# A change to a kernel

A Trainium2 kernel in raw Bass. Each change is traced through the code before it is run; then its result is given, and at the end why.

## The inputs

From the reference program:

~~~python
D_MODEL = 1024
BATCH = 1
SEQ = 1024
DEPTH = 2
DEC_BATCH = 8
DEC_SEQ = 8
PAST_LEN = 512
PAGE_SIZE = 128
N_MIXERS = 2
N_GDN = (DEPTH + 1) // 2
N_NSA = DEPTH // 2
GDN_HEADS = 8
GDN_DK = 128
GDN_DV = 128
GDN_CONV = 4
GDN_CHUNK = 64
GDN_QKV = GDN_HEADS * (2 * GDN_DK + GDN_DV)
GDN_IN = GDN_QKV + GDN_HEADS * GDN_DV + 2 * GDN_HEADS
NSA_HEADS = 16
NSA_KV_GROUPS = 2
NSA_HPG = NSA_HEADS // NSA_KV_GROUPS
NSA_DH = 64
NSA_KV_DIM = NSA_KV_GROUPS * NSA_DH
CMP_LEN = 32
CMP_STRIDE = 16
CMP_HID = 256
SEL_BLOCK = 64
SEL_TOP = 16
WINDOW = 512
Q_BLOCK = 128
NSA_IN = NSA_HEADS * NSA_DH + 6 * NSA_KV_DIM + 3 * NSA_HEADS
D_FF = ((-(-8 * D_MODEL // 3) + 255) // 256) * 256
RMS_EPS = 1e-6
L2_EPS = 1e-6
NEG_BIG = -1e30
kernel_name = 'hybrid_gdn_nsa_decoder_step'
~~~

The reference program's inputs, by name, type and shape:

~~~text
x_prompt: float32 [1, 1024, 1024]
x_sample: float32 [8, 8, 1024]
cache_nsa_kv: float32 [1, 40, 128, 4, 2, 64]
cache_nsa_win: float32 [1, 8, 512, 2, 2, 64]
state_gdn: float32 [1, 8, 8, 128, 128]
state_gdn_conv: float32 [1, 8, 3, 3072]
page_table: int32 [8, 4]
norm1_w: float32 [2, 1024]
norm2_w: float32 [2, 1024]
final_norm_w: float32 [1024]
gdn_w_in: float32 [1, 1024, 4112]
gdn_conv_w: float32 [1, 4, 3072]
gdn_A_log: float32 [1, 8]
gdn_dt_bias: float32 [1, 8]
gdn_norm_w: float32 [1, 128]
gdn_w_out: float32 [1, 1024, 1024]
nsa_w_in: float32 [1, 1024, 1840]
nsa_pe_k: float32 [1, 32, 64]
nsa_pe_v: float32 [1, 32, 64]
nsa_cmp_w1_k: float32 [1, 2048, 256]
nsa_cmp_w2_k: float32 [1, 256, 64]
nsa_cmp_w1_v: float32 [1, 2048, 256]
nsa_cmp_w2_v: float32 [1, 256, 64]
nsa_w_out: float32 [1, 1024, 1024]
ffn_w_in: float32 [2, 1024, 5632]
ffn_w_out: float32 [2, 2816, 1024]
~~~

## The kernel

This version passes the check below. Parts that the changes do not touch are left out, as marked.

~~~python
from contextlib import ExitStack
import numpy as np
import concourse.bass as bass
from concourse import mybir
F32 = mybir.dt.float32
I32 = mybir.dt.int32
ALU = mybir.AluOpType
ACT = mybir.ActivationFunctionType
AX = mybir.AxisListType
ds = bass.ds
P = 128
D = 1024
KD = D // P
TP = 1024
NB, TS = 8, 8
NS = NB * TS
NT = TP + NS
HG = 8
# ... lines 19 to 21 left out
DFF = 2816
KF = DFF // P
NH = 16
DH = 64
NPG = 4
NPHYS = 40
NCMP = 63
# ... lines 29 to 31 left out
CH = [(0, 363), (363, 363), (726, 362)]
CONST = {}
def const_table():
    cols = []
    def add(name, a):
# ... lines 37 to 66 left out
    add("s_new_add", np.where(k8 <= t, 0, NEG))
    add("s_far_add", np.where(k8 >= t, 0, NEG))
    add("eps", np.full((P, 1), EPS))
    add("eps_dk", np.full((P, 1), EPS * P))
    add("one", np.ones((P, 1)))
    return np.concatenate(cols, 1)
const_table()
NCONST = sum(w for _, w in CONST.values())
class Core:
    pass
def open_core(nc, ctx, io):
    c = Core()
# ... lines 79 to 84 stand in the diff
    c.xT = sb("xT", KD * NT)[:, :].rearrange("p (k t) -> p k t", k=KD)
    c.xn = sb("xn", KD * NT)[:, :].rearrange("p (k t) -> p k t", k=KD)
    c.xTf = c.xT.rearrange("p k t -> p (k t)")
    c.xnf = c.xn.rearrange("p k t -> p (k t)")
    c.normw = sb("normw", P)[:, :]
    c.convw = sb("convw", 96)[:, :]
    c.W = 32900
    c.work = sb("work", c.W)
    c.tail = c.W - 24 * 24 - 24 * 27 - 54 * HG
# ... lines 94 to 99 left out
    c.at = 0
    return c
def const(c, name):
    o, w = CONST[name]
    return c.ct[:, o:o + w]
def take(c, cols):
    a = c.work[:, c.at:c.at + cols]
    c.at += cols
    assert c.at <= c.W, c.at
    return a
def bank(c, b, n=1):
    return c.ps[:, 512 * b:512 * (b + n)]
def proj_acc(c, first):
    return [bank(c, first + b)[:, 0:n] for b, (_, n) in enumerate(CH)]
def proj_psum(c, slot):
    o = 1536 * slot
    return [c.ps[:, o + 512 * b:o + 512 * b + n] for b, (_, n) in enumerate(CH)]
def proj_parts(c, first):
    o = 512 * first
    two = c.ps[:, o:o + 1024].rearrange("p (b n) -> p b n", b=2)[:, :, 0:CH[1][1]]
    return [(0, CH[2][0], two), (CH[2][0], CH[2][1], c.ps[:, o + 1024:o + 1024 + CH[2][1]])]
def like(a, acc):
    return a if len(acc.shape) == 2 else a.rearrange("p (b n) -> p b n", b=2)
def sems(nc, ctx, c, *names):
    c.n += 1
    new = [nc.alloc_semaphore(f"{n}_{c.n}") for n in names]
    c.open_sems += new
# ... lines 127 to 135 stand in the diff
    rows = take(c, 9 * D).rearrange("p (t d) -> p t d", t=9)
    cv = take(c, QKV)
    vec = take(c, 4 * P)
    with ExitStack() as ctx:
        ld, ldc, tr, ev, zero, cpy = sems(nc, ctx, c, "loaded", "consts_loaded", "turned", "evacuated", "zeroed", "zero2")
        with nc.Block() as block:
            @block.sync
            def _(sp):
                sp.dma_start(c.ct[:, :], io["consts"]).then_inc(ldc, 16)
                sp.dma_start(rows[:, 0:8, :], io["x_prompt"][0].rearrange("(t p) d -> p t d", p=P)).then_inc(ld, 16)
                sp.dma_start(rows[0:NS, 8, :], io["x_sample"].rearrange("b t d -> (b t) d")).then_inc(ld, 16)
# ... lines 147 to 155 left out
            def _(pool):
                pool.memset(vec[:, :], 0.0).then_inc(zero, 1)
# ... lines 158 to 162 left out
            def _(pe):
                pe.wait_ge(ldc, 16)
                pe.wait_ge(ld, 9 * 16)
                for n, (src, dst) in enumerate(jobs):
                    if n >= 8:
                        pe.wait_ge(ev, n - 7)
                    r = src.shape[0]
                    pe.transpose(bank(c, n % 8)[:, 0:r], src, const(c, "ident")[0:r, 0:r]).then_inc(tr, 1)
            @block.vector
            def _(dve):
                for n, (src, dst) in enumerate(jobs):
                    dve.wait_ge(tr, n + 1)
                    w = dst.shape[1]
                    dve.tensor_copy(dst, bank(c, n % 8)[:, 0:w]).then_inc(ev, 1)
def norm_stage(c, which, out, base):
    nc = c.nc
    c.at = base
    sq = take(c, 2 * NT).rearrange("p (s t) -> p s t", s=2)
    rt = take(c, NT)
    with ExitStack() as ctx:
        sqr, ss, root, inv, done = sems(nc, ctx, c, "squared", "summed", "rooted", "inverted", "normed")
        acc = proj_psum(c, 0)
        with nc.Block() as block:
            @block.scalar
            def _(act):
                for k in range(KD):
                    if k >= 2:
                        act.wait_ge(ss, k - 1)
                    act.activation(sq[:, k % 2, :], c.xT[:, k, :], ACT.Square).then_inc(sqr, 1)
                act.wait_ge(ss, KD)
                for (o, w), a in zip(CH, acc):
                    act.activation(rt[:, o:o + w], a, ACT.Sqrt, bias=const(c, "eps"), scale=1.0 / D).then_inc(root, 1)
            @block.tensor
            def _(pe):
                for k in range(KD):
                    pe.wait_ge(sqr, k + 1)
                    for n, ((o, w), a) in enumerate(zip(CH, acc)):
                        mm = pe.matmul(a, const(c, "ones"), sq[:, k % 2, o:o + w], start=(k == 0), stop=(k == KD - 1))
                    mm.then_inc(ss, 1)
            @block.vector
            def _(dve):
                dve.wait_ge(root, 3)
                dve.reciprocal(rt[:, :], rt[:, :]).then_inc(inv, 1)
                dve.wait_ge(inv, 1)
                for k in range(KD):
                    dve.scalar_tensor_tensor(out=out[:, k, :], in0=c.xT[:, k, :], scalar=c.normw[:, which * 8 + k:which * 8 + k + 1],
                                             in1=rt[:, :], op0=ALU.mult, op1=ALU.mult).then_inc(done, 1)
def mm_tile(pe, dst, w, rhs, nk):
    for (o, n), a in zip(CH, dst):
# ... lines 212 to 280 stand in the diff
                        o = (i + 1) * (2 * P) + j * P
                        sp.dma_start(wb[2 * j], w_in[:, :, ds(o, P)]).then_inc(gw[j], 16)
# ... lines 283 to 298 stand in the diff
                        act.wait_ge(gmm, i * 2 + j + 1)
                        act.wait_ge(prod, i * 4 + 2 * j + 1)
                        for o, n, acc in proj_parts(c, 0):
# ... lines 302 to 307 stand in the diff
                        dve.wait_ge(umm, i * 2 + j + 1)
                        dve.wait_ge(silu, i * 4 + 2 * j + 3)
# ... lines 310 to 318 stand in the diff
    nc, io = c.nc, c.io
    c.at = 0
    wba = take(c, KD * 16).rearrange("p (k f) -> p k f", k=KD)
    row = take(c, 16)
    ba = take(c, 144)
    t1, t2, t3 = take(c, 72), take(c, 72), take(c, 72)
    rb = take(c, 16)
    gs, tot = take(c, 72), take(c, 72)
    par = c.par.rearrange("p (h q c) -> p q c h", h=HG, q=6)
# ... lines 328 to 330 left out
    with ExitStack() as ctx:
        ld, z, pm, step, a1, pg = sems(nc, ctx, c, "gate_inputs", "zeroed", "products", "vector_step", "scalar_step", "sums")
        with nc.Block() as block:
            @block.sync
            def _(sp):
                sp.dma_start(wba, io["gdn_w_in"][0].rearrange("(k p) f -> p k f", p=P)[:, :, 4096:4112]).then_inc(ld, 16)
                sp.dma_start(row[0:1, 0:8], io["gdn_dt_bias"]).then_inc(ld, 16)
                sp.dma_start(row[0:1, 8:16], io["gdn_A_log"]).then_inc(ld, 16)
            @block.gpsimd
            def _(pool):
                pool.memset(ba, 0.0).then_inc(z, 1)
                pool.memset(gs, 0.0).then_inc(z, 1)
                pool.memset(tot, 0.0).then_inc(z, 1)
# ... lines 344 to 359 left out
            def _(act):
                act.wait_ge(step, 4)
                act.activation(par[:, BETA], ba3[:, :, 0:8], ACT.Sigmoid).then_inc(a1, 1)
                act.activation(rb[:, 8:16], rb[:, 8:16], ACT.Exp).then_inc(a1, 1)
                act.activation(t2, t2, ACT.Exp, scale=-1.0).then_inc(a1, 1)
                act.wait_ge(a1, 3)
                act.activation(t2, t2, ACT.Ln, bias=const(c, "one")).then_inc(a1, 1)
                act.wait_ge(step, 11)
                act.activation(par[:, TAIL], v(gs), ACT.Exp).then_inc(a1, 1)
                act.activation(par[:, ETOT], v(tot), ACT.Exp).then_inc(a1, 1)
# ... lines 370 to 422 left out
    return next(FILL[k] for k in (step, step[:2], step[0], None) if k in FILL)
def step_of(count):
    done = 0
# ... lines 426 to 430 left out
def gdn_stage(c):
    nc, io = c.nc, c.io
    c.at = 0
    w = [take(c, KD * P).rearrange("p (k f) -> p k f", k=KD) for _ in range(4)]
    yT = take(c, HG * NT)
    qT, kT, vT, zT = [take(c, NT) for _ in range(4)]
    nxt = [take(c, NT) for _ in range(4)]
    cin = take(c, 3 + TP + NB * (3 + TS))
    sq = take(c, NT)
# ... lines 440 to 448 left out
    st = [st0, st1]
    w_in = io["gdn_w_in"][0].rearrange("(k p) f -> p k f", p=P)
# ... lines 451 to 472 left out
    class Turn:
        def __init__(self, parts, more):
            self.left = sorted(parts, key=lambda e: e[0]) if more else []
        def before(self, *step):
            while self.left and step_of(self.left[0][0]) <= STEPS.index(step):
                self.left.pop(0)[1]()
    with ExitStack() as ctx:
        names = ["parked", "states_loaded", "states_stored", "state_out"] + [f"w{j}_loaded" for j in range(4)]
        (parked, s0l, sns, sto, *wl) = sems(nc, ctx, c, *names)
        (pj, hist, raw, conv, sil, sqd, ssd, rooted, nconv, kq, vz, lnd) = sems(
            nc, ctx, c, "tile_projected", "history_set", "tile_copied", "conv_done", "activated",
            "squared", "summed", "root_ready", "conv_rows_kept", "key_query_ready", "gate_ready", "log_taken")
# ... lines 485 to 492 left out
        with nc.Block() as block:
# ... lines 494 to 800 left out
            def _(dve):
# ... lines 802 to 805 left out
                def conv_tap(n, j, t, settle, first=False):
# ... lines 807 to 818 left out
                    ins = dve.scalar_tensor_tensor(out=ys, in0=sview(cin, t, TS), scalar=tap, in1=ys, op0=ALU.mult, op1=ALU.add)
# ... lines 820 to 823 left out
                def normed(n, j):
                    dve.wait_ge(rooted, n * 2 + 2)
                    dve.tensor_tensor((qT, kT)[j], nxt[j], rq[j], ALU.mult).then_inc(kq, 1)
                def head(i, more):
# ... lines 828 to 840 left out
                    for gi, g in enumerate(GROUPS):
# ... lines 842 to 846 left out
                        for k in range(g["n"]):
                            gc = par(GCUM, g["c0"] + k, g["r"])
                            dve.tensor_scalar(blk(e1, g, k), ps(C, g, k), gc, 0.0, ALU.subtract, ALU.max)
                            ins = dve.tensor_scalar(blk(e2, g, k), ps(C, g, k), gc, 0.0, ALU.subtract, ALU.min)
# ... lines 851 to 913 left out
                    for b in range(NB):
                        ins = dve.scalar_tensor_tensor(out=sn[:, b * P:(b + 1) * P], in0=s0[:, b * P:(b + 1) * P], scalar=eb[:, b:b + 1],
# ... lines 916 to 941 left out
            def _(pool):
# ... lines 943 to 955 left out
                def head(i, more):
                    turn = Turn([(T_END[j], lambda j=j: conv_edges(i + 1, j, False)) for j in range(3)], more)
                    for gi, g in enumerate(GROUPS):
                        turn.before("p3", gi)
                        pool.wait_ge(v3, i * 3 + gi + 1)
                        for l, s in enumerate(g["lv"]):
# ... lines 962 to 964 left out
                            pool.tensor_tensor(grp(ml, g), grp(lt, g), mask(f"mt{s}", g), ALU.mult).then_inc(mlr, 1)
                        if gi == 1:
                            for k in range(NC):
                                if k:
                                    turn.before("kS", k)
                                turn.before("u", k)
                                turn.before("dS", k)
                    turn.before("kss")
                for j in range(3):
                    conv_edges(0, j, True)
                with pool.Fori(0, HG - 1) as i:
                    head(i, True)
# ... lines 977 to 993 stand in the diff
                    if n >= 8:
                        pe.wait_ge(ev, n - 7)
                    pe.transpose(bank(c, n % 8)[0:27, 0:P], c.newconv[:, n * 27:(n + 1) * 27], const(c, "ident")).then_inc(tr, 1)
            @block.vector
            def _(dve):
# ... lines 999 to 1029 stand in the diff
                    sp.wait_ge(ev, 8 * t + 8)
                    if t < 8:
                        sp.dma_start(io["out0"][0, t * P:(t + 1) * P, :], rows[:, t, :]).then_inc(st_, 16)
                    else:
                        sp.dma_start(io["out1"].rearrange("b t d -> (b t) d"), rows[0:NS, t, :]).then_inc(st_, 16)
                sp.wait_ge(st_, 9 * 16)
class Nsa:
    pass
def nsa_buffers(c):
    c.at = 0
    a = Nsa()
    a.qTf = take(c, HG * NT)
    a.qT = a.qTf.rearrange("p (k t) -> p k t", k=HG)
    a.kvT = take(c, 6 * NT).rearrange("p (k t) -> p k t", k=6)
    a.rows = take(c, 9 * 6 * P).rearrange("p (t f) -> p t f", t=9)
    a.gates = take(c, 9 * 48).rearrange("p (t f) -> p t f", t=9)
    a.kc = take(c, 320)
    a.vcp = take(c, P)
    a.vcs = take(c, NB * P)
    a.vnew = take(c, NB * 2 * P)
# ... lines 1050 to 1081 stand in the diff
                sp.dma_start(park, a.gates[0:NS, 8, :]).then_inc(gst, 16)
                sp.wait_ge(gst, 16)
                for gh in range(NH):
                    sp.dma_start(a.sgates[gh * TS:(gh + 1) * TS, :].rearrange("t (b r) -> t b r", b=NB),
                                 park[:, gh * 3:gh * 3 + 3].rearrange("(b t) r -> t b r", b=NB)).then_inc(vn, 16)
                sp.wait_ge(ev, len(jobs))
                for b in range(NB):
                    for n, k in enumerate((3, 5)):
                        o = (b * 2 + n) * P
                        sp.dma_start(a.vnew[0:TS, o:o + P], a.rows[b * TS:(b + 1) * TS, 8, k * P:(k + 1) * P]).then_inc(vn, 16)
                sp.dma_start(io["out2"][0, 0].rearrange("(t p) k g d -> p t (k g d)", p=P), a.rows[:, 0:8, 0:512]).then_inc(st, 16)
                sp.dma_start(io["out3"][0].rearrange("b t k g d -> (b t) (k g d)"), a.rows[0:NS, 8, 0:512]).then_inc(st, 16)
                sp.dma_start(io["out4"][0, 0].rearrange("(t p) k g d -> p t (k g d)", p=P), a.rows[:, 4:8, 512:768]).then_inc(st, 16)
                for b in range(NB):
                    sp.dma_start(io["out5"][0, b].rearrange("r k g d -> r (k g d)")[PAST - TS:PAST],
                                 a.rows[b * TS:(b + 1) * TS, 8, 512:768]).then_inc(st, 16)
                sp.wait_ge(st, 16 * (4 + NB))
                sp.wait_ge(vn, 16 * (NH + 2 * NB))
            @block.tensor
            def _(pe):
                pe.wait_ge(wl, 16)
# ... lines 1103 to 1114 left out
            def _(act):
                act.wait_ge(gm, 1)
                act.activation(a.gates[:, 0:8, :], bank(c, 0)[:, 0:384].rearrange("p (t f) -> p t f", t=8), ACT.Sigmoid).then_inc(gd, 1)
                act.activation(a.gates[0:NS, 8, :], bank(c, 0)[0:NS, 384:432], ACT.Sigmoid).then_inc(gd, 1)
            @block.vector
            def _(dve):
                for n, (t, k) in enumerate(jobs):
                    dve.wait_ge(tr, n + 1)
                    r = P if t < 8 else NS
                    dve.tensor_copy(a.rows[0:r, t, k * P:(k + 1) * P], bank(c, 1 + n % 7)[0:r, 0:P]).then_inc(ev, 1)
def compress_stage(c, a):
    nc, io = c.nc, c.io
    c.at = a.free
    NPAIR = TP // 2 + NB * PAST // 2
    NW = NPAIR // 8
    LJ = 16
    xp = take(c, 2 * (NPAIR + LJ)).rearrange("p (g n) -> p g n", g=2)
    hid = take(c, 4 * NW).rearrange("p (n m) -> p n m", n=4)
    w2 = take(c, 4 * DH).rearrange("p (k n f) -> p k n f", k=2, n=2)
    bias = take(c, 4)
    SLOTS = NB * NPG // 2
    ring = c.xnf[:, 0:SLOTS * 256].rearrange("p (s q f) -> p s q f", s=SLOTS, q=2)
    w1 = c.xnf[:, 4096:8192].rearrange("p (j f) -> p j f", j=LJ)
    pos = c.xnf[0:LJ, 8192:8192 + 2 * P].rearrange("p (k f) -> p k f", k=2)
    pool_d = io["cache_nsa_kv"][0].rearrange("n (t q) k f d -> n k t q (f d)", q=2)
    PIECES, JOBS = 4, 11
    LP = LJ // PIECES
    with ExitStack() as ctx:
        wl = sems(nc, ctx, c, *[f"w1_piece{q}_loaded" for q in range(PIECES)])
        pgl = sems(nc, ctx, c, *[f"pages{q}_loaded" for q in range(4)])
        w2l, pel, tr, kept, pm, bc, hd, om, od = sems(
            nc, ctx, c, "w2_loaded", "positions_loaded", "turned", "pairs_kept", "piece_multiplied", "bias_copied",
            "hidden_done", "out_product", "out_copied")
        with nc.Block() as block:
# ... lines 1149 to 1160 left out
            def _(pool):
                for kind in range(2):
                    for q in range(4):
                        if kind:
                            pool.wait_ge(tr, 5 + 2 * q)
                        with pool.Fori(0, 4) as i:
                            for hf in range(2):
                                page = pool.value_load(c.pages[0:1, ds(i * 2 + (q * 8 + hf), 1)], min_val=0, max_val=NPHYS - 1)
                                dst = c.xnf[hf * 64:hf * 64 + 64, ds(i * 256 + q * 1024, 256)].rearrange("p (q f) -> p q f", q=2)
# ... lines 1170 to 1227 left out
            def _(dve):
# ... lines 1229 to 1242 left out
                def keep_bias(kind):
# ... lines 1244 to 1246 left out
                    for n in range(4):
                        ins = dve.tensor_copy(bias[:, n:n + 1], bank(c, n)[:, NW:NW + 1])
# ... lines 1249 to 1261 left out
            def _(act):
                for kind in range(2):
                    act.wait_ge(bc, kind + 1)
                    if kind:
                        act.wait_ge(om, 1)
                    for n in range(4):
                        ins = act.activation(hid[:, n, :], bank(c, n)[:, 0:NW], ACT.Silu, bias=bias[:, n:n + 1])
                    ins.then_inc(hd, 1)
def prompt_attention(c, a):
    nc = c.nc
    c.at = a.free
# ... lines 1273 to 1283 left out
        w0 = max(0, i - 4)
# ... lines 1285 to 1298 left out
    S, W = 0, 1024
    with ExitStack() as ctx:
        qc, sc, mx, ex, tr, kept, okept, pv, cb, dc, mc = sems(
            nc, ctx, c, "queries_copied", "scores_done", "maxima_ready", "probs_ready", "group_turned", "group_kept", "output_kept",
            "unit_multiplied", "combined", "vector_chain", "masked")
        with nc.Block() as block:
# ... lines 1305 to 1397 left out
            def _(dve):
# ... lines 1399 to 1423 left out
                with dve.Fori(0, HG) as t:
# ... lines 1425 to 1429 left out
                    def coefficients(u):
# ... lines 1431 to 1436 left out
                        if u == 0 or u == 1:
                            settle(ins)
                            ins = dve.tensor_tensor(coef[:, o:o + 1], coef[:, o:o + 1], const(c, "row_has_cmp"), ALU.mult)
                        settle(ins)
                    def combine(u):
# ... lines 1442 to 1445 left out
                        acc = [c.ps[:, 3072 + 512 * (u % 2) + br * P + g * DH:3072 + 512 * (u % 2) + br * P + (g + 1) * DH] for br in range(3)]
# ... lines 1447 to 1470 left out
def sample_attention(c, a):
    nc, io = c.nc, c.io
    c.at = a.free
# ... lines 1474 to 1491 left out
    with ExitStack() as ctx:
        kl0, kl1, wnl, kt_, ktc, qc, sc, scp, mx, ex, cf, tr, ev, pv, cb, ot, od, vc, used = sems(
# ... lines 1494 to 1497 left out
        with nc.Block() as block:
            @block.gpsimd
            def _(pool):
                pool.sem_inc(pv, 1)
                with pool.Fori(0, NB // 2) as i:
                    for j in range(2):
                        pool.wait_ge(pv, i * 2 + 1)
                        for n in range(NPG):
                            page = pool.value_load(c.pages[0:1, ds(i * 8 + j * 4 + n, 1)], min_val=0, max_val=NPHYS - 1)
                            pool.dma_start(kv[j][:, n, :], pool_d[ds(page, 1), :, 256:512].rearrange("o p f -> p (o f)")).then_inc(kl[j], 16)
            @block.sync
            def _(sp):
                sp.dma_start(wn, win_d[0]).then_inc(wnl, 16)
                with sp.Fori(0, NB - 1) as b:
                    sp.wait_ge(pv, b + 2)
                    sp.dma_start(wn, win_d[ds(b + 1, 1)].rearrange("o p n f -> p (o n) f")).then_inc(wnl, 16)
# ... lines 1514 to 1530 left out
            def _(pe):
                with pe.Fori(0, NB // 2) as i:
                    for j in range(2):
# ... lines 1534 to 1544 left out
                        for g in range(2):
                            rows = slice(g * DH, (g + 1) * DH)
# ... lines 1547 to 1567 left out
            def _(dve):
                CHAIN = 6
                with dve.Fori(0, NB) as b:
# ... lines 1571 to 1589 left out
                    for br, (o, n) in enumerate(RANGE):
                        ins = dve.tensor_reduce(nmax[:, br:br + 1], sb[:, o:o + n], AX.X, ALU.max, negate=True)
# ... lines 1592 to 1595 left out
                    for x in range(3):
                        dve.wait_ge(tr, b * 3 + x + 1)
                        ws = [w for *_, w in GR[x]]
                        lo = 0
                        while lo < len(ws):
# ... lines 1601 to 1603 left out
                            ins = dve.tensor_copy(pts[x % 2][0:ws[lo], lo * P:hi * P], bank(c, 5 + x % 2)[0:ws[lo], lo * P:hi * P])
                            lo = hi
                        ins.then_inc(ev, 1)
                    dve.wait_ge(pv, b + 2)
                    acc = bank(c, 7)
                    settle(dve.tensor_scalar(ob[:, 0:DH], acc[:, 0:DH], coef[:, 0:1], None, ALU.mult))
                    for br in (1, 2):
                        settle(dve.scalar_tensor_tensor(out=ob[:, 0:DH], in0=acc[:, br * DH:(br + 1) * DH], scalar=coef[:, br:br + 1],
                                                        in1=ob[:, 0:DH], op0=ALU.mult, op1=ALU.add))
                    dve.tensor_copy(ob[:, DH:P], ob[:, 0:DH]).then_inc(cb, 1)
                    dve.wait_ge(ot, b + 1)
                    xo = c.xn[:, :, ds(b * TS + TP, TS)]
                    dve.tensor_copy(xo[0:DH], bank(c, 0)[0:DH, 0:NS].rearrange("p (h t) -> p h t", h=HG))
                    dve.tensor_copy(xo[DH:P], bank(c, 0)[DH:P, NS:P].rearrange("p (h t) -> p h t", h=HG)).then_inc(od, 1)
                    assert n_chain[0] == CHAIN, n_chain
            @block.scalar
            def _(act):
                with act.Fori(0, NB) as b:
                    act.wait_ge(mx, b + 1)
# ... lines 1623 to 1655 stand in the diff
        'ffn_w_in', 'ffn_w_out']
_OUTS = [(1, 1024, 1024), (8, 8, 1024), (1, 1, 1024, 4, 2, 64), (1, 8, 8, 4, 2, 64), (1, 1, 512, 2, 2, 64),
         (1, 8, 512, 2, 2, 64), (1, 1, 8, 128, 128), (1, 8, 8, 128, 128), (1, 1, 3, 3072), (1, 8, 3, 3072)]
def kernel(**inputs):
    import concourse.bacc as _bacc
    from concourse.bass_utils import run_bass_kernel_spmd as _run
    nc = _bacc.Bacc("TRN2", target_bir_lowering=False, num_devices=1)
    arrays, io = {}, {}
    for name in _INS:
        a = np.ascontiguousarray(inputs[name])
        arrays[f"in_{name}_dram"] = a
        io[name] = nc.dram_tensor(f"in_{name}_dram", a.shape, mybir.dt.from_np(a.dtype), kind="ExternalInput").ap()
    table = const_table()
    arrays["in_consts_dram"] = table
    io["consts"] = nc.dram_tensor("in_consts_dram", table.shape, F32, kind="ExternalInput").ap()
    for i, shape in enumerate(_OUTS):
        io[f"out{i}"] = nc.dram_tensor(f"out_{i}_dram", shape, F32, kind="ExternalOutput").ap()
# ... lines 1673 to 1675 left out
~~~

## The check

Each version is built for the chip and then run in the instruction-level simulator with its race detector on. The run must end, and the outputs must be finite and agree with the reference within bounds. A version can fail by a data race, a semaphore race, a deadlock, NaN or inf, wrong values, a read of memory that it has not written, or a refusal by the build. The simulator fills memory that was never written with NaN and refuses most reads of bytes that still belong to an earlier tile.

## Change 1, to the kernel above

~~~diff
--- before.py
+++ after.py
@@ -79,6 +79,7 @@
     c.nc, c.io = nc, io
     c.n = 0
     c.open_sems = []
+    c.in_flight = []
     def sb(name, cols):
         return ctx.enter_context(nc.sbuf_tensor(name, [P, cols], F32))
     c.ct = sb("consts", NCONST)
@@ -127,9 +128,9 @@
     return new
 def recycle_semaphores(c):
     c.nc.all_engine_barrier()
-    c.nc.clear_and_free_semaphores(c.open_sems)
+    c.nc.clear_and_free_semaphores([s for s in c.open_sems if s not in c.in_flight])
     c.nc.all_engine_barrier()
-    c.open_sems = []
+    c.open_sems = list(c.in_flight)
 def load_stage(c):
     nc, io = c.nc, c.io
     c.at = 0
@@ -212,69 +213,160 @@
         for k in range(nk):
             mm = pe.matmul(a, w[:, k, :], rhs[:, k, o:o + n], start=(k == 0), stop=(k == nk - 1))
     return mm
-def proj_stage(c, nk, tiles, src, rhs, wbuf, evac):
+class Norm:
+    def __init__(self, which, ssq, sq):
+        self.which, self.ssq, self.sq = which, ssq, sq
+def normalise(c, dve, p, j, inv, n, done):
+    o, w = CH[j]
+    dve.reciprocal(p.sq[:, o:o + w], p.sq[:, o:o + w]).then_inc(inv, 1)
+    dve.wait_ge(inv, n)
+    for k in range(KD):
+        dve.scalar_tensor_tensor(out=c.xn[:, k, o:o + w], in0=c.xT[:, k, o:o + w], scalar=c.normw[:, p.which * 8 + k:p.which * 8 + k + 1],
+                                 in1=p.sq[:, o:o + w], op0=ALU.mult, op1=ALU.mult).then_inc(done, 1)
+def square_sum(c, pe, p, j, b):
+    o, w = CH[j]
+    pe.matmul(bank(c, b)[:, 0:w], const(c, "ones"), p.ssq[:, o:o + w], start=True, stop=False)
+    return pe.matmul(bank(c, b)[:, 0:w], const(c, "ones"), p.sq[:, o:o + w], start=False, stop=True)
+def root_of(c, act, p, j, b):
+    o, w = CH[j]
+    return act.activation(p.sq[:, o:o + w], bank(c, b)[:, 0:w], ACT.Sqrt, bias=const(c, "eps"), scale=1.0 / D)
+def mm_first(c, pe, p, dst, w, normed, summed):
+    for j, ((o, n), a) in enumerate(zip(CH, dst)):
+        if j == 1:
+            square_sum(c, pe, p, 2, 6).then_inc(summed, 1)
+        for k in range(KD):
+            if j:
+                pe.wait_ge(normed, KD * (j - 1) + k + 1)
+            mm = pe.matmul(a, w[:, k, :], c.xn[:, k, o:o + n], start=(k == 0), stop=(k == KD - 1))
+    return mm
+def out_stage(c, nk, src, rhs, wbuf, wl, issued, p, after=None, back=None):
     nc = c.nc
+    npc = len(src(0, 0))
+    half = KD // 2 - 1
     with ExitStack() as ctx:
-        w0, w1, mm0, mm1, free0, free1 = sems(
-            nc, ctx, c, "w0_loaded", "w1_loaded", "tile0_done", "tile1_done", "tile0_taken", "tile1_taken")
-        wl, mmd, free = (w0, w1), (mm0, mm1), (free0, free1)
-        npc = len(src(0, 0))
+        mm0, mm1, free0, free1, last, upd, sqd, added, summed, root, inv, done = sems(
+            nc, ctx, c, "tile0_done", "tile1_done", "tile0_taken", "tile1_taken", "last_tile_chunk", "last_rows_updated", "rows_squared",
+            "squares_added", "squares_summed", "rooted", "inverted", "normed")
+        mmd, free = (mm0, mm1), (free0, free1)
         with nc.Block() as block:
             @block.sync
             def _(sp):
-                for j in range(2):
+                for j in range(issued, 2):
                     for dst, s in src(j, j):
                         sp.dma_start(dst, s).then_inc(wl[j], 16)
-                with sp.Fori(0, tiles // 2 - 1) as i:
+                with sp.Fori(0, half) as i:
                     for j in range(2):
                         sp.wait_ge(mmd[j], i + 1)
                         for dst, s in src(2 * i + 2 + j, j):
                             sp.dma_start(dst, s).then_inc(wl[j], 16)
+                if after:
+                    after(sp, mmd[0])
             @block.tensor
             def _(pe):
-                with pe.Fori(0, tiles // 2) as i:
+                def tile(i, j):
+                    pe.wait_ge(wl[j], (i + 1) * (16 * npc))
+                    pe.wait_ge(free[j], i * 2 + 1)
+                    mm_tile(pe, proj_psum(c, j), wbuf[j], rhs, nk).then_inc(mmd[j], 1)
+                with pe.Fori(0, half) as i:
                     for j in range(2):
-                        pe.wait_ge(wl[j], (i + 1) * (16 * npc))
-                        pe.wait_ge(free[j], i * 2 + 1)
-                        mm_tile(pe, proj_psum(c, j), wbuf[j], rhs, nk).then_inc(mmd[j], 1)
+                        tile(i, j)
+                tile(half, 0)
+                pe.wait_ge(wl[1], (half + 1) * (16 * npc))
+                pe.wait_ge(free[1], half * 2 + 1)
+                for j, ((o, n), a) in enumerate(zip(CH, proj_psum(c, 1))):
+                    for k in range(nk):
+                        if j and k == nk // 2:
+                            pe.wait_ge(added, KD)
+                            pe.wait_ge(sqd, KD - 1 + j)
+                            square_sum(c, pe, p, j - 1, 5 + j).then_inc(summed, 1)
+                        mm = pe.matmul(a, wbuf[1][:, k, :], rhs[:, k, o:o + n], start=(k == 0), stop=(k == nk - 1))
+                    mm.then_inc(last, 1)
             @block.vector
             def _(dve):
+                dve.memset(p.ssq, 0.0).then_inc(added, 1)
                 for j in range(2):
                     dve.sem_inc(free[j], 1)
-                with dve.Fori(0, tiles // 2) as i:
+                if back is not None:
+                    dve.wait_ge(back, 16)
+                def tile(i, j):
+                    dve.wait_ge(mmd[j], i + 1)
+                    for o, n, acc in proj_parts(c, 3 * j):
+                        x = like(c.xTf[:, ds((2 * i + j) * NT + o, n)], acc)
+                        dve.tensor_tensor(x, x, acc, ALU.add).then_inc(free[j], 1)
+                    dve.wait_ge(added, i * 2 + j + 1)
+                    dve.wait_ge(sqd, i * 2 + j + 1)
+                    dve.tensor_tensor(p.ssq, p.ssq, p.sq, ALU.add).then_inc(added, 1)
+                def last_rows(j):
+                    o, n = CH[j]
+                    dve.wait_ge(last, j + 1)
+                    dve.tensor_tensor(c.xT[:, KD - 1, o:o + n], c.xT[:, KD - 1, o:o + n], proj_psum(c, 1)[j], ALU.add).then_inc(upd, 1)
+                with dve.Fori(0, half) as i:
                     for j in range(2):
-                        dve.wait_ge(mmd[j], i + 1)
-                        for ins in evac(dve, i * 2 + j, proj_parts(c, 3 * j)):
-                            ins.then_inc(free[j], 1)
-def out_stage(c, nk, src, rhs, wbuf):
-    def evac(dve, m, parts):
-        for o, n, acc in parts:
-            x = like(c.xTf[:, ds(m * NT + o, n)], acc)
-            yield dve.tensor_tensor(x, x, acc, ALU.add)
-    proj_stage(c, nk, KD, src, rhs, wbuf, evac)
-def ffn_stages(c, layer):
+                        tile(i, j)
+                tile(half, 0)
+                last_rows(0)
+                last_rows(1)
+                dve.wait_ge(upd, 1)
+                dve.wait_ge(root, 1)
+                normalise(c, dve, p, 0, inv, 1, done)
+                last_rows(2)
+            @block.scalar
+            def _(act):
+                def tile(i, j):
+                    act.wait_ge(free[j], i * 2 + 3)
+                    act.wait_ge(added, i * 2 + j + 1)
+                    act.activation(p.sq, c.xTf[:, ds((2 * i + j) * NT, NT)], ACT.Square).then_inc(sqd, 1)
+                with act.Fori(0, half) as i:
+                    for j in range(2):
+                        tile(i, j)
+                tile(half, 0)
+                act.wait_ge(added, KD)
+                for j, (o, n) in enumerate(CH):
+                    act.wait_ge(upd, j + 1)
+                    act.activation(p.sq[:, o:o + n], c.xT[:, KD - 1, o:o + n], ACT.Square).then_inc(sqd, 1)
+                    if j < 2:
+                        act.wait_ge(summed, j + 1)
+                        root_of(c, act, p, j, 6 + j).then_inc(root, 1)
+def ffn_buffers(c):
+    c.at = 0
+    f = Nsa()
+    f.hid = take(c, KF * NT)
+    low = c.at
+    f.sg = take(c, NT)
+    f.wb = [take(c, KD * P).rearrange("p (k f) -> p k f", k=KD) for _ in range(4)]
+    first = take(c, KF * P)
+    c.at = low
+    f.ssq, f.sq = take(c, NT), take(c, NT)
+    second = take(c, KF * P)
+    f.wo = [a.rearrange("p (k f) -> p k f", k=KF) for a in (first, second)]
+    f.late = f.wo[0]
+    return f
+def ffn_first_weights(c, layer):
+    f = ffn_buffers(c)
+    sem = sems(c.nc, None, c, *[f"{a}{j}" for a in ("gate_w_loaded", "up_w_loaded") for j in range(2)])
+    c.in_flight = sem
+    w_in = c.io["ffn_w_in"][layer].rearrange("(k p) f -> p k f", p=P)
+    def issue(sp, tile_done):
+        for j in range(2):
+            sp.dma_start(f.wb[2 * j], w_in[:, :, j * P:(j + 1) * P]).then_inc(sem[j], 16)
+            sp.dma_start(f.wb[2 * j + 1], w_in[:, :, DFF + j * P:DFF + (j + 1) * P]).then_inc(sem[2 + j], 16)
+    return sem, issue
+def ffn_stages(c, layer, pre, before, which, after):
     nc, io = c.nc, c.io
-    c.at = 0
-    hid = take(c, KF * NT)
+    f = ffn_buffers(c)
+    hid, sg, wb, wo = f.hid, f.sg, f.wb, f.wo
     hid3 = hid.rearrange("p (k t) -> p k t", k=KF)
-    hbase = c.at
-    norm_stage(c, 2 + layer, c.xn, 0)
-    c.at = hbase
-    sg = take(c, NT)
-    wb = [take(c, KD * P).rearrange("p (k f) -> p k f", k=KD) for _ in range(4)]
     w_in = io["ffn_w_in"][layer].rearrange("(k p) f -> p k f", p=P)
     w_out = io["ffn_w_out"][layer].rearrange("(k p) f -> p k f", p=P)
     with ExitStack() as ctx:
-        names = [f"{a}{j}" for a in ("gate_w_loaded", "up_w_loaded") for j in range(2)]
-        gw0, gw1, uw0, uw1 = sems(nc, ctx, c, *names)
-        gmm, umm, silu, prod = sems(nc, ctx, c, "gate_done", "up_done", "silu_done", "hidden_done")
-        gw, uw = (gw0, gw1), (uw0, uw1)
+        gw, uw = pre[0:2], pre[2:4]
+        gmm, umm, silu, prod, ow0, ow1, normed, summed, root, inv = sems(
+            nc, ctx, c, "gate_done", "up_done", "silu_done", "hidden_done", "out_w0_loaded", "out_w1_loaded", "normed", "squares_summed",
+            "rooted", "inverted")
         with nc.Block() as block:
             @block.sync
             def _(sp):
-                for j in range(2):
-                    sp.dma_start(wb[2 * j], w_in[:, :, j * P:(j + 1) * P]).then_inc(gw[j], 16)
-                    sp.dma_start(wb[2 * j + 1], w_in[:, :, DFF + j * P:DFF + (j + 1) * P]).then_inc(uw[j], 16)
+                sp.dma_start(wo[0], w_out[:, :, 0:P]).then_inc(ow0, 16)
                 with sp.Fori(0, KF // 2 - 1) as i:
                     for j in range(2):
                         sp.wait_ge(umm, i * 2 + j + 1)
@@ -283,16 +375,25 @@
                         sp.dma_start(wb[2 * j + 1], w_in[:, :, ds(o + DFF, P)]).then_inc(uw[j], 16)
             @block.tensor
             def _(pe):
-                with pe.Fori(0, KF // 2) as i:
+                def pair(i, j, first):
+                    pe.wait_ge(gw[j], (i + 1) * 16)
+                    pe.wait_ge(silu, i * 4 + 2 * j + 1)
+                    if first:
+                        mm_first(c, pe, before, proj_psum(c, 0), wb[0], normed, summed).then_inc(gmm, 1)
+                    else:
+                        mm_tile(pe, proj_psum(c, 0), wb[2 * j], c.xn, KD).then_inc(gmm, 1)
+                    pe.wait_ge(uw[j], (i + 1) * 16)
+                    pe.wait_ge(prod, i * 4 + 2 * j + 1)
+                    mm_tile(pe, proj_psum(c, 1), wb[2 * j + 1], c.xn, KD).then_inc(umm, 1)
+                pair(0, 0, True)
+                pair(0, 1, False)
+                with pe.Fori(1, KF // 2) as i:
                     for j in range(2):
-                        pe.wait_ge(gw[j], (i + 1) * 16)
-                        pe.wait_ge(silu, i * 4 + 2 * j + 1)
-                        mm_tile(pe, proj_psum(c, 0), wb[2 * j], c.xn, KD).then_inc(gmm, 1)
-                        pe.wait_ge(uw[j], (i + 1) * 16)
-                        pe.wait_ge(prod, i * 4 + 2 * j + 1)
-                        mm_tile(pe, proj_psum(c, 1), wb[2 * j + 1], c.xn, KD).then_inc(umm, 1)
+                        pair(i, j, False)
             @block.scalar
             def _(act):
+                act.wait_ge(summed, 1)
+                root_of(c, act, before, 2, 6).then_inc(root, 1)
                 act.sem_inc(silu, 1)
                 with act.Fori(0, KF // 2) as i:
                     for j in range(2):
@@ -302,6 +403,9 @@
                             act.activation(like(sg[:, o:o + n], acc), acc, ACT.Silu).then_inc(silu, 1)
             @block.vector
             def _(dve):
+                normalise(c, dve, before, 1, inv, 1, normed)
+                dve.wait_ge(root, 1)
+                normalise(c, dve, before, 2, inv, 2, normed)
                 dve.sem_inc(prod, 1)
                 with dve.Fori(0, KF // 2) as i:
                     for j in range(2):
@@ -310,9 +414,9 @@
                         for o, n, acc in proj_parts(c, 3):
                             dve.tensor_tensor(like(hid[:, ds((i * 2 + j) * NT + o, n)], acc), like(sg[:, o:o + n], acc), acc,
                                               ALU.mult).then_inc(prod, 1)
-    flat = c.xnf
-    wo = [flat[:, j * KF * P:(j + 1) * KF * P].rearrange("p (k f) -> p k f", k=KF) for j in range(2)]
-    out_stage(c, KF, lambda m, j: [(wo[j], w_out[:, :, ds(m * P, P)])], hid3, wo)
+    p = Norm(which, f.ssq, f.sq)
+    out_stage(c, KF, lambda m, j: [(wo[j], w_out[:, :, ds(m * P, P)])], hid3, wo, (ow0, ow1), 1, p, after)
+    return p
 BETA, NBETA, GCUM, TAIL, ETOT, LOGA = range(6)
 NPAR = 6 * 9
 def gate_stage(c):
@@ -977,17 +1081,21 @@
                 head(HG - 1, False)
     c.at = 0
     conv_rows = take(c, QKV)
+    c.at = (HG + 12) * NT
+    wo = [take(c, KD * P).rearrange("p (k f) -> p k f", k=KD) for _ in range(2)]
+    p = Norm(2, take(c, NT), take(c, NT))
+    w_out = io["gdn_w_out"][0].rearrange("(k p) f -> p k f", p=P)
     with ExitStack() as ctx:
-        back, tr, ev, st_ = sems(nc, ctx, c, "residual_back", "turned", "evacuated", "conv_stored")
+        back, tr, ev, st_, ow0, ow1 = sems(nc, ctx, c, "residual_back", "turned", "evacuated", "conv_stored", "out_w0_loaded", "out_w1_loaded")
         with nc.Block() as block:
             @block.sync
             def _(sp):
+                sp.dma_start(wo[0], w_out[:, :, 0:P]).then_inc(ow0, 16)
+                sp.dma_start(wo[1], w_out[:, :, P:2 * P]).then_inc(ow1, 16)
                 sp.dma_start(c.xTf, park).then_inc(back, 16)
                 sp.wait_ge(ev, 24)
                 sp.dma_start(io["out8"][0, 0], conv_rows[0:3, :]).then_inc(st_, 16)
                 sp.dma_start(io["out9"][0].rearrange("b r f -> (b r) f"), conv_rows[3:27, :]).then_inc(st_, 16)
-                sp.wait_ge(st_, 32)
-                sp.wait_ge(back, 16)
             @block.tensor
             def _(pe):
                 for n in range(24):
@@ -999,31 +1107,47 @@
                 for n in range(24):
                     dve.wait_ge(tr, n + 1)
                     dve.tensor_copy(conv_rows[0:27, n * P:(n + 1) * P], bank(c, n % 8)[0:27, 0:P]).then_inc(ev, 1)
-    wo = [conv_rows[:, j * 1024:(j + 1) * 1024].rearrange("p (k f) -> p k f", k=KD) for j in range(2)]
-    w_out = io["gdn_w_out"][0].rearrange("(k p) f -> p k f", p=P)
-    out_stage(c, KD, lambda m, j: [(wo[j], w_out[:, :, ds(m * P, P)])], yT.rearrange("p (k t) -> p k t", k=HG), wo)
-def final_stage(c):
+    pre, issue = ffn_first_weights(c, 0)
+    def after(sp, tile_done):
+        sp.wait_ge(st_, 32)
+        issue(sp, tile_done)
+    out_stage(c, KD, lambda m, j: [(wo[j], w_out[:, :, ds(m * P, P)])], yT.rearrange("p (k t) -> p k t", k=HG), wo, (ow0, ow1), 2, p,
+              after, back)
+    return p, pre
+def final_stage(c, before):
     nc, io = c.nc, c.io
-    norm_stage(c, 4, c.xn, 0)
     c.at = 0
     rows = take(c, 9 * D).rearrange("p (t d) -> p t d", t=9)
     jobs = [(t, k) for t in range(9) for k in range(KD)]
     with ExitStack() as ctx:
-        tr, ev, st_ = sems(nc, ctx, c, "turned", "evacuated", "rows_stored")
+        tr, ev, st_, normed, summed, root, inv = sems(nc, ctx, c, "turned", "evacuated", "rows_stored", "normed", "squares_summed", "rooted",
+                                                      "inverted")
         with nc.Block() as block:
             @block.tensor
             def _(pe):
+                square_sum(c, pe, before, 2, 6).then_inc(summed, 1)
+                pe.wait_ge(root, 1)
                 for n, (t, k) in enumerate(jobs):
                     if n >= 8:
                         pe.wait_ge(ev, n - 7)
                     r = P if t < 8 else NS
+                    reach = next(j for j, (o, w) in enumerate(CH) if t * P + r <= o + w)
+                    if reach:
+                        pe.wait_ge(normed, KD * (reach - 1) + k + 1)
                     pe.transpose(bank(c, n % 8)[0:r, 0:P], c.xn[:, k, t * P:t * P + r], const(c, "ident")).then_inc(tr, 1)
             @block.vector
             def _(dve):
+                normalise(c, dve, before, 1, inv, 1, normed)
+                dve.wait_ge(root, 1)
+                normalise(c, dve, before, 2, inv, 2, normed)
+            @block.scalar
+            def _(act):
+                act.wait_ge(summed, 1)
+                root_of(c, act, before, 2, 6).then_inc(root, 1)
                 for n, (t, k) in enumerate(jobs):
-                    dve.wait_ge(tr, n + 1)
+                    act.wait_ge(tr, n + 1)
                     r = P if t < 8 else NS
-                    dve.tensor_copy(rows[0:r, t, k * P:(k + 1) * P], bank(c, n % 8)[0:r, 0:P]).then_inc(ev, 1)
+                    act.activation(rows[0:r, t, k * P:(k + 1) * P], bank(c, n % 8)[0:r, 0:P], ACT.Copy).then_inc(ev, 1)
             @block.sync
             def _(sp):
                 for t in range(9):
@@ -1050,32 +1174,99 @@
     a.sgates = take(c, NB * 3)
     a.free = c.at
     return a
-def nsa_project(c, a):
+def nsa_weights(c):
+    f = ffn_buffers(c)
+    flat = f.late.rearrange("p k f -> p (k f)")
+    return [flat[:, j * D:(j + 1) * D].rearrange("p (k f) -> p k f", k=KD) for j in range(2)], flat[:, 2 * D:2 * D + KD * 48].rearrange(
+        "p (k f) -> p k f", k=KD)
+def nsa_query_weights(c, wb, m, j):
+    w_in = c.io["nsa_w_in"][0].rearrange("(k p) f -> p k f", p=P)
+    return [(wb[j][:, :, g * DH:(g + 1) * DH], w_in[:, :, ds(m * DH + g * HG * DH, DH)]) for g in range(2)]
+def nsa_first_weights(c):
+    wb, wg = nsa_weights(c)
+    sem = sems(c.nc, None, c, "query_w0_loaded", "query_w1_loaded", "gate_w_loaded")
+    c.in_flight = sem
+    def issue(sp, tile_done):
+        sp.wait_ge(tile_done, KD // 2)
+        for j in range(2):
+            for dst, s in nsa_query_weights(c, wb, j, j):
+                sp.dma_start(dst, s).then_inc(sem[j], 16)
+        sp.dma_start(wg, c.io["nsa_w_in"][0].rearrange("(k p) f -> p k f", p=P)[:, :, 1792:1840]).then_inc(sem[2], 16)
+    return sem, issue
+def nsa_project(c, a, pre, before):
     nc, io = c.nc, c.io
-    c.at = a.free
     w_in = io["nsa_w_in"][0].rearrange("(k p) f -> p k f", p=P)
-    wb = [take(c, KD * P).rearrange("p (k f) -> p k f", k=KD) for _ in range(2)]
-    wg = take(c, KD * 48).rearrange("p (k f) -> p k f", k=KD)
-    def q_src(m, j):
-        return [(wb[j][:, :, g * DH:(g + 1) * DH], w_in[:, :, ds(m * DH + g * HG * DH, DH)]) for g in range(2)]
-    def q_evac(dve, m, parts):
-        for o, n, acc in parts:
-            yield dve.tensor_scalar(like(a.qTf[:, ds(m * NT + o, n)], acc), acc, DH ** -0.5, None, ALU.mult)
-    proj_stage(c, KD, HG, q_src, c.xn, wb, q_evac)
+    wb, wg = nsa_weights(c)
+    qw0, qw1, wl = pre
+    wq = (qw0, qw1)
     kvf = a.kvT.rearrange("p k t -> p (k t)")
-    def kv_evac(dve, m, parts):
-        for o, n, acc in parts:
-            yield dve.tensor_copy(like(kvf[:, ds(m * NT + o, n)], acc), acc)
-    proj_stage(c, KD, 6, lambda m, j: [(wb[j], w_in[:, :, ds(m * P + D, P)])], c.xn, wb, kv_evac)
+    NQ, NK = HG // 2, 3
+    with ExitStack() as ctx:
+        mm0, mm1, free0, free1, kw0, kw1, normed, summed, root, inv = sems(
+            nc, ctx, c, "tile0_done", "tile1_done", "tile0_taken", "tile1_taken", "kv_w0_loaded", "kv_w1_loaded", "normed", "squares_summed",
+            "rooted", "inverted")
+        mmd, free, wk = (mm0, mm1), (free0, free1), (kw0, kw1)
+        with nc.Block() as block:
+            @block.sync
+            def _(sp):
+                with sp.Fori(0, NQ - 1) as i:
+                    for j in range(2):
+                        sp.wait_ge(mmd[j], i + 1)
+                        for dst, s in nsa_query_weights(c, wb, 2 * i + 2 + j, j):
+                            sp.dma_start(dst, s).then_inc(wq[j], 16)
+                with sp.Fori(0, NK) as i:
+                    for j in range(2):
+                        sp.wait_ge(mmd[j], i + NQ)
+                        sp.dma_start(wb[j], w_in[:, :, ds(i * (2 * P) + (D + j * P), P)]).then_inc(wk[j], 16)
+            @block.tensor
+            def _(pe):
+                def query(i, j, first):
+                    pe.wait_ge(wq[j], i * 32 + 32)
+                    pe.wait_ge(free[j], i * 2 + 1)
+                    if first:
+                        mm_first(c, pe, before, proj_psum(c, j), wb[j], normed, summed).then_inc(mmd[j], 1)
+                    else:
+                        mm_tile(pe, proj_psum(c, j), wb[j], c.xn, KD).then_inc(mmd[j], 1)
+                query(0, 0, True)
+                query(0, 1, False)
+                with pe.Fori(1, NQ) as i:
+                    for j in range(2):
+                        query(i, j, False)
+                with pe.Fori(0, NK) as i:
+                    for j in range(2):
+                        pe.wait_ge(wk[j], i * 16 + 16)
+                        pe.wait_ge(free[j], i * 2 + (NQ * 2 + 1))
+                        mm_tile(pe, proj_psum(c, j), wb[j], c.xn, KD).then_inc(mmd[j], 1)
+            @block.scalar
+            def _(act):
+                act.wait_ge(summed, 1)
+                root_of(c, act, before, 2, 6).then_inc(root, 1)
+            @block.vector
+            def _(dve):
+                for j in range(2):
+                    dve.sem_inc(free[j], 1)
+                normalise(c, dve, before, 1, inv, 1, normed)
+                dve.wait_ge(root, 1)
+                normalise(c, dve, before, 2, inv, 2, normed)
+                with dve.Fori(0, NQ) as i:
+                    for j in range(2):
+                        dve.wait_ge(mmd[j], i + 1)
+                        for o, n, acc in proj_parts(c, 3 * j):
+                            dve.tensor_scalar(like(a.qTf[:, ds((i * 2 + j) * NT + o, n)], acc), acc, DH ** -0.5, None,
+                                              ALU.mult).then_inc(free[j], 1)
+                with dve.Fori(0, NK) as i:
+                    for j in range(2):
+                        dve.wait_ge(mmd[j], i + (NQ + 1))
+                        for o, n, acc in proj_parts(c, 3 * j):
+                            dve.tensor_copy(like(kvf[:, ds((i * 2 + j) * NT + o, n)], acc), acc).then_inc(free[j], 1)
     park = nc.dram_tensor("decode_gates", (NS, 48), F32).ap()
     jobs = [(t, k) for t in range(9) for k in range(6)]
     with ExitStack() as ctx:
-        wl, gm, gd, tr, ev, gst, vn, st = sems(nc, ctx, c, "gate_w_loaded", "gates_multiplied", "gates_done", "turned", "evacuated",
+        gm, gd, tr, ev, gst, vn, st = sems(nc, ctx, c, "gates_multiplied", "gates_done", "turned", "evacuated",
                                                "gates_parked", "new_rows_placed", "rows_stored")
         with nc.Block() as block:
             @block.sync
             def _(sp):
-                sp.dma_start(wg, w_in[:, :, 1792:1840]).then_inc(wl, 16)
                 sp.dma_start(io["out5"][0].rearrange("b r k g d -> b r (k g d)")[:, 0:PAST - TS],
                              io["cache_nsa_win"][0].rearrange("b r k g d -> b r (k g d)")[:, TS:PAST]).then_inc(st, 16)
                 sp.wait_ge(gd, 2)
@@ -1623,33 +1814,37 @@
                     for br, (o, n) in enumerate(RANGE):
                         ins = act.activation(pb[:, o:o + n], sb[:, o:o + n], ACT.Exp, bias=nmax[:, br:br + 1], accum_out=rsum[:, br:br + 1])
                     ins.then_inc(ex, 1)
-def nsa_layer(c):
-    norm_stage(c, 1, c.xn, 0)
+def nsa_layer(c, pre, before):
     a = nsa_buffers(c)
-    nsa_project(c, a)
+    nsa_project(c, a, pre, before)
     compress_stage(c, a)
     prompt_attention(c, a)
     sample_attention(c, a)
-    c.at = a.free
+    c.at = 0
     wb = [take(c, KD * P).rearrange("p (k f) -> p k f", k=KD) for _ in range(2)]
+    p = Norm(3, take(c, NT), take(c, NT))
     w_out = c.io["nsa_w_out"][0]
     def src(m, j):
         return [(wb[j][g * DH:(g + 1) * DH, :, :],
                  w_out[g * 512:(g + 1) * 512, ds(m * P, P)].rearrange("(h d) f -> d h f", d=DH)) for g in range(2)]
-    out_stage(c, KD, src, c.xn, wb)
+    wl = sems(c.nc, None, c, "out_w0_loaded", "out_w1_loaded")
+    nxt, issue = ffn_first_weights(c, 1)
+    out_stage(c, KD, src, c.xn, wb, wl, 0, p, issue)
+    return p, nxt
 def hybrid_decoder_kernel(nc, io):
     with ExitStack() as ctx:
         c = open_core(nc, ctx, io)
         load_stage(c)
         norm_stage(c, 0, c.xn, 0)
         gate_stage(c)
-        gdn_stage(c)
-        ffn_stages(c, 0)
+        p, pre = gdn_stage(c)
+        nsa_pre, issue = nsa_first_weights(c)
+        p = ffn_stages(c, 0, pre, p, 1, issue)
         recycle_semaphores(c)
-        nsa_layer(c)
+        p, pre = nsa_layer(c, nsa_pre, p)
         recycle_semaphores(c)
-        ffn_stages(c, 1)
-        final_stage(c)
+        p = ffn_stages(c, 1, pre, p, 4, None)
+        final_stage(c, p)
 _INS = ['x_prompt', 'x_sample', 'cache_nsa_kv', 'cache_nsa_win', 'state_gdn', 'state_gdn_conv', 'page_table',
         'norm1_w', 'norm2_w', 'final_norm_w', 'gdn_w_in', 'gdn_conv_w', 'gdn_A_log', 'gdn_dt_bias', 'gdn_norm_w', 'gdn_w_out',
         'nsa_w_in', 'nsa_pe_k', 'nsa_pe_v', 'nsa_cmp_w1_k', 'nsa_cmp_w2_k', 'nsa_cmp_w1_v', 'nsa_cmp_w2_v', 'nsa_w_out',
~~~

### Trace

1. Hunks in the diff's order.
 - `open_core`, `recycle_semaphores`: an `in_flight` list spared from the clear.
 - `proj_stage` becomes `out_stage`, fused with the next norm: `p.ssq`, `p.sq`, `last/upd/sqd/added/summed/root`, PSUM banks 0-5 plus 6 and 7.
 - `ffn_buffers`, `ffn_first_weights`: offsets in `work`, early DMAs into `wb`.
 - `ffn_stages`: `wo[0]` loaded early, the rest of the norm done inside.
 - `gdn_stage` tail: `wo`, `Norm(2, ...)` at `(HG + 12) * NT`, removed waits on `st_` and `back`, an `after` hook.
 - `final_stage`: norm remainder, evacuation moved to ACT.
 - `nsa_weights`, `nsa_first_weights`, `nsa_project`: weights in `f.late`, one joined block.
 - `nsa_layer`, driver: `Norm(3, ...)`, handing on of `pre` and `p`.

2. Semaphore recycling. Does a clear hit a live load? The first recycle follows `ffn_stages(c, 0, ...)`; `in_flight` then holds the three NSA semaphores, so they survive. `nsa_layer` replaces the list by the four FFN ones before the second recycle. The first FFN four are cleared after their last wait. Closed.

3. `out_stage` counters. `free[j]` starts at 1 and gains 2 per tile from the two `proj_parts`. PE for tile (i, j) waits `i * 2 + 1`; ACT waits `i * 2 + 3`, the state after that tile's adds. Trip 0: 3; i = 2: 7; `tile(half, 0)`, i = 3: 9. `added` is 1 after the memset. For tile t, ACT waits t + 1, squares, `sqd` becomes t + 1; DVE waits `added` t + 1 and `sqd` t + 1, and `added` becomes t + 2. Tile 6 ends at 8 = KD, which ACT and PE await. One `p.sq` is reused safely between ACT and DVE.

4. The last tile. PE at j = 1 waits `sqd` 8, at j = 2 `sqd` 9. ACT's chunk 0 square makes 8 and needs `upd` 1, which needs `last` 1, which PE gave after chunk 0. Chunk 1 likewise: PE finishes j = 1, `last` 2, `upd` 2, `sqd` 9. `square_sum` uses bank 6, then 7, and `root_of` reads `6 + j` for j = 0, 1. Is there a cycle through DVE? `last_rows(1)` precedes the wait on `root`, and `root` 1 needs only `summed` 1. No cycle. DVE's normalise of chunk 0 reads `p.sq[0:363]` after `root`; ACT does not write those columns again.

5. Removed waits in the GDN tail. `back` is now awaited by DVE in `out_stage` before it touches `xTf`; ACT reads `xT` only behind `free`. `st_` is awaited in `after`. The wait on `ev` 24 remains before the `conv_rows` stores. `wo` no longer lies in `conv_rows`, so those stores have no overwriter there. Closed.

6. Offsets in the GDN tail, columns of `work`. NT = 1088. `c.at = 20 * 1088 = 21760`. `wo[0]` is 21760-22784, `wo[1]` 22784-23808. `Norm(2, take(c, NT), take(c, NT))` gives `ssq` 23808-24896 and `sq` 24896-25984. `yT` starts after four 1024-column weights: 4096-12800, disjoint.

7. Offsets of the early FFN weights. `ffn_buffers` sets `c.at = 0`; `hid` takes KF * NT = 22 * 1088 = 23936. `sg` is 23936-25024. `wb[0]` is 25024-26048, `wb[1]` 26048-27072, `wb[2]` and `wb[3]` up to 29120. `wb[0]` and the GDN `p.sq` share columns 25024-25984. Are they live at one time?

8. Issue point. `out_stage` runs `after(sp, mmd[0])` behind `sp.Fori(0, half)`, half = 3. Its last wait is `sp.wait_ge(mmd[1], 3)`, so tile 5 is multiplied. `after` then does `sp.wait_ge(st_, 32)`, stores begun in the prior block, and calls `issue`. In `ffn_first_weights`, `issue` ignores `tile_done` and starts `sp.dma_start(f.wb[2 * j], ...)`, for j = 0 into 25024-26048.

9. What uses `p.sq` from there. ACT has yet to square tile 6 with `act.activation(p.sq, c.xTf[...], ACT.Square)` over 24896-25984, and may not have done tile 5. DVE reads all of `p.sq` into `p.ssq`. ACT then writes the three chunk squares and two roots, and PE reads `p.sq` in `square_sum`. Their waits are `free`, `added`, `sqd`, `upd`, `summed`; none is `gw0`, which the DMA increments, and SP waits on none of ACT's or DVE's counters after its issue. Nothing orders the DMA write with these accesses. The Trainium skill's DMA page (DMA: Bandwidth & Descriptors) gives the completion semaphore as the ordering a kernel author has for a DMA.

10. Could a later boundary save it? The next block awaits `gw[0]` 16 only on PE before `mm_first`. There DVE runs `normalise(c, dve, before, 1, ...)` on `p.sq[:, 363:726]`, columns 25259-25622, and `root_of` writes chunk 2 at 25622-25984, while `wb[0]` must hold the gate weights. Both contents are needed at once, so even a fixed timing damages one. The overlap is by address, on every schedule.

11. The other uses of the pattern. NSA out: `wb` 0-2048, `ssq` 2048-3136, `sq` 3136-4224, against early `wb[0]` at 25024: disjoint. FFN: `ssq` 23936-25024, `sq` 25024-26112, second `wo` 26112-28928, `late` 29120-31936; the NSA query weights go into `late` after `wait_ge(tile_done, 4)`, the last use of `wo[0]` at tile 6, and need 2048 + 384 = 2432 of 2816 columns. Disjoint from the norm buffers. `a.free` is left open here.

12. `final_stage`: jobs for t = 0, 1 end at 256 within chunk 0; t = 2 ends at 384, so reach 1 waits `normed` k + 1; t = 5 ends at 768, reach 2 waits 8 + k + 1. PE waits `root` 1 before bank 6 is reused. Closed.

13. Weighing. Counters and banks hold; the GDN tail places `p.sq` over the region where the early gate weights of layer 0 land. The forecast is a data race between that SP DMA and the ACT, DVE and PE accesses of `p.sq` in the first `out_stage`, met before any output is compared. Wrong values would follow from the same overlap but rank second.

Verdict before the run: it fails with a data race (chance of passing: 4 in 100).

### Result

The version failed with a data race.

~~~text
RaceCondition: Single-core race (core 0)
WRITE(work) without proper synchronization with prior op READ(work) which is DVE instruction #1332, but this WRITE is only synchronized with DVE instructions through #1328. The current op is SDMA packets on HWDGE queue of SP (qSPDynamicHW) engines 0,1,2,3,4,5,6,7,8,9,10,11,12,13,14,15 (#81 on engine 0).
Prior Instruction I-3506 : DVE TensorTensor wait:S[rows_squared_12]>=R[DVE_tmp_3502] out=[dt.float32@work_set+23808:[[32900, 128], [1, 1088]]] in=[dt.float32@work_set+23808:[[32900, 128], [1, 1088]], dt.float32@work_set+24896:[[32900, 128], [1, 1088]]] op=AluOpType.add  update:S[squares_added_12]++1
Current Instruction I-3339 :  SP DMACopy wait:S[conv_stored_10]>=32 out=[dt.float32@work_set+25024:[[32900, 128], [128, 8], [1, 128]]] in=[dt.float32@in_ffn_w_in_dram_set:[[5632, 128], [720896, 8], [1, 128]]] queue=qSPDynamicHW mode=Copy oob_is_err=True cce_op=AluOpType.bypass single_packet=False ant_dge_precooked=True  update:S[gate_w_loaded0_11]+=16
~~~

## Trying a fix

Steps 7 to 9 found this fault. DVE #1332 (I-3506) reads p.sq at work 24896 with length 1088; SP's I-3339 writes wb[0] from 25024. SP's ordering reaches only DVE #1328. A disjoint home for Norm(2) removes the overlap and keeps the early load.

~~~diff
--- before.py
+++ after.py
@@ -1084,4 +1084,5 @@
     c.at = (HG + 12) * NT
     wo = [take(c, KD * P).rearrange("p (k f) -> p k f", k=KD) for _ in range(2)]
+    c.at = (HG + 4) * NT
     p = Norm(2, take(c, NT), take(c, NT))
     w_out = io["gdn_w_out"][0].rearrange("(k p) f -> p k f", p=P)
~~~

The norm buffers become 13056-14144 and 14144-15232, clear of yT, which ends at 12800, of wo at 21760-23808 and of the early weights from 25024. They reuse the finished qT, kT and vT columns. In the FFN, hid reaches them only after gate products that follow normed. The NSA placement is already disjoint. The risk is a later fault that the first stop hid. Chance of passing: 85 in 100.

The patched version deadlocked.

~~~text
DeadlockException: Deadlock detected!
simulate(): machine quiescent with 50 timeline(s) still parked — deadlock:
  core 0 I-10411: parked on SemWait { wait: SyncWait { sync_type: semaphore, id: 201, ant_name: Some("up_done_14"), wait_mode: sem_ge_reg, wait_value: None, wait_reg: Some("SP_tmp_3628") }, receive_overhead_ns: 0 }
  core 0 I-3662: parked on DeviceAcquire { device: Engine { engine: PE, component: WAIT_STAGE }, role: OTHER, parts: DeviceParts { mask: 65535, mode: 0 } }
  core 0 I-3662: parked on SemWait { wait: SyncWait { sync_type: semaphore, id: 202, ant_name: Some("silu_done_14"), wait_mode: sem_ge_imm, wait_value: Some(1), wait_reg: None }, receive_overhead_ns: 29 }
  core 0 I-3663: parked on DeviceAcquire { device: Engine { engine: PE, component: WAIT_STAGE }, role: OTHER, parts: DeviceParts { mask: 65535, mode: 0 } }
[cut]
~~~

### A second try, on top of the first

The first fault is gone: the race on wb[0] no longer stops the run, and a second fault that it hid now shows. PE's I-3662 is parked on silu_done_14 >= 1, which is pe.wait_ge(silu, 1) in pair(0, 0, True) of the first ffn_stages. Only act.sem_inc(silu, 1) can supply that count. The change put act.wait_ge(summed, 1) and root_of ahead of it. But summed comes from square_sum inside mm_first, which PE issues only behind its silu wait. PE waits for ACT and ACT for PE; SP's I-10411, parked on up_done_14, only follows. The initial count must come before ACT's wait on summed. It may: it frees banks 0-2 and sg, while root_of uses bank 6 and p.sq. Moving it keeps every later count. nsa_project already gives its free counts first, and final_stage has no such count.

~~~diff
--- before.py
+++ after.py
@@ -393,7 +393,7 @@
             @block.scalar
             def _(act):
+                act.sem_inc(silu, 1)
                 act.wait_ge(summed, 1)
                 root_of(c, act, before, 2, 6).then_inc(root, 1)
-                act.sem_inc(silu, 1)
                 with act.Fori(0, KF // 2) as i:
                     for j in range(2):
~~~

PE now passes silu 1, multiplies chunk 0 and issues square_sum; ACT then gives root, and DVE's 16 normed counts release chunks 1 and 2. DVE's prod count follows its normalise, which needs nothing behind PE's prod wait, so no cycle is left there. The silu totals stay i * 4 + 2 * j + 1. The NSA and final stages have not yet run, so a further hidden fault is the remaining risk. Chance of passing: 87 in 100.

The patched version passed the check.

The last run confirms that both cures hold together; the move of `Norm(2, ...)` had also ended the race in the run before. The patch cures both faults and adds no order: `act.sem_inc(silu, 1)` waits for one thing less, and the early loads stay. The check does not prove each NSA or final hunk by itself, and the patched version was not run on a chip. One sentence of the second try is false: the first `silu` count frees only banks 0-2 for PE, while `sg` is freed for ACT by `prod`; the move is safe all the same. That `qT`, `kT` and `vT` are finished when `Norm(2, ...)` takes their columns rests on the end of the GDN block, whose body is partly left out.

## Why change 1 failed

Two rules decide the case. By the first message, a write needs synchronisation with the prior read of the same columns, and no wait of SP between its last loop wait and `issue` covers the later uses of `p.sq`. Before the change, the FFN weights were loaded in the block of `ffn_stages` itself, behind `out_stage` and `norm_stage`, so no norm buffer was live beside them.

A chip would be harmed: by the code, the square of chunk 2 goes to 25622-25984 while `wb[0]` must keep gate weights there. The Trainium skill's DMA page (DMA: Bandwidth & Descriptors) places any wait before a DMA on the issuing sequencer, and SP has none for these uses of `p.sq`.

The second rule is that a priming count must not stand behind a wait on work that the count itself releases. Before the change, `act.sem_inc(silu, 1)` was the first line of ACT's part of that block, and the norm was finished in an earlier one.

The trace in hindsight. The forecast of the trace was right. Steps 7 to 9 decided it: the shared columns 25024-25984 and an issue that ignores `tile_done`.

Step 13, "Counters and banks hold", is false. The deadlock on `silu` lay behind the race, and the run after the first patch met it. The patched version puts `act.sem_inc(silu, 1)` first and passed.

Step 9, "Their waits are `free`, `added`, `sqd`, `upd`, `summed`", is incomplete: DVE also waits on `mmd`, `last`, `root` and `inv`. The race stands.

Step 11 left `a.free` open; the patched version keeps that layout and passed the check.

To carry over. When a stage starts the next stage's loads early, compute both stages' column ranges from their separate `c.at` bases and compare every buffer still live. When work is put in front of a priming `sem_inc`, check that it does not await work which that increment releases.
